# A change to a kernel

A Trainium2 kernel in Tile. Each change is traced through the code before it is run; then its result is given, and at the end why.

## The inputs

From the reference program:

~~~python
D_MODEL = 1024
BATCH = 1
SEQ = 1024
DEPTH = 1
HEAD_DIM = 64
N_Q_HEADS = 8
N_KV_HEADS = 2
Q_REP = N_Q_HEADS // N_KV_HEADS
ATTN_WIDTH = N_Q_HEADS * HEAD_DIM
KV_WIDTH = N_KV_HEADS * HEAD_DIM
WINDOW = 128
ATTN_BLOCK = 128
N_GMLP_GROUPS = 8
GMLP_WIDTH = D_MODEL - ATTN_WIDTH
GMLP_GROUP_DIM = GMLP_WIDTH // N_GMLP_GROUPS
CHUNK = 128
MIX_WIDTH = ATTN_WIDTH + GMLP_WIDTH
IN_WIDTH = ATTN_WIDTH + 2 * KV_WIDTH + 2 * GMLP_WIDTH
N_EXPERTS = 32
TOP_K = 4
D_FF = D_MODEL
SWIGLU_LIMIT = 7.0
SWIGLU_ALPHA = 1.702
MOE_BLOCK = 128
LN_EPS = 1e-5
DEEPNORM_ALPHA = (2.0 * DEPTH) ** 0.25
DEEPNORM_BETA = (8.0 * DEPTH) ** -0.25
NEG_INF = -1e30
kernel_name = "hybrid_swa_sink_gmlp_moe_deepnorm"
~~~

The reference program's inputs, by name, type and shape:

~~~text
x: float32 [1, 1024, 1024]
w_in: float32 [1, 1024, 1792]
b_in: float32 [1, 1792]
sinks: float32 [1, 8]
ln_v_g: float32 [1, 512]
ln_v_b: float32 [1, 512]
w_spatial: float32 [1, 8, 128, 128]
b_spatial: float32 [1, 8, 128]
w_out: float32 [1, 1024, 1024]
b_out: float32 [1, 1024]
ln1_g: float32 [1, 1024]
ln1_b: float32 [1, 1024]
w_router: float32 [1, 1024, 32]
b_router: float32 [1, 32]
w_gate: float32 [1, 32, 1024, 1024]
b_gate: float32 [1, 32, 1024]
w_up: float32 [1, 32, 1024, 1024]
b_up: float32 [1, 32, 1024]
w_down: float32 [1, 32, 1024, 1024]
b_down: float32 [1, 32, 1024]
ln2_g: float32 [1, 1024]
ln2_b: float32 [1, 1024]
~~~

## The kernel

This version passes the check below. Parts that the changes do not touch are left out, as marked.

~~~python
import math
from contextlib import ExitStack
import concourse.bass as bass
import concourse.tile as tile
from concourse import mybir
from concourse._compat import with_exitstack
F32 = mybir.dt.float32
F32R = mybir.dt.float32r
F16 = mybir.dt.float16
I32 = mybir.dt.int32
AF = mybir.ActivationFunctionType
OP = mybir.AluOpType
AX = mybir.AxisListType
PSUM = bass.MemoryType.PSUM
DRAM = bass.MemoryType.DRAM
S, D, NB = 1024, 1024, 8
ALPHA = 2.0 ** 0.25
EPS = 1e-5
NEG = -1e30
SENT = -3.0e38
BIG = 3.0e38
NE = 32
LIMIT = 7.0
# ... lines 24 to 37 stand in the diff
    def __init__(self, tc, ctx, a):
        self.tc, self.nc, self.a = tc, tc.nc, a
        self.base = ctx.enter_context(tc.tile_pool(name="base", bufs=1))
        self.dram = ctx.enter_context(tc.tile_pool(name="dram", bufs=1, space=DRAM))
    def consts(self):
        nc, p, a = self.nc, self.base, self.a
        self.iden = p.tile([128, 128], F32, name="iden")
        self.amask = p.tile([128, 2, 128], F32, name="amask")
        ones = self.amask[:, 0]
        nc.gpsimd.memset(ones, 1.0)
        nc.gpsimd.affine_select(self.iden, ones, pattern=[[-1, 128]], compare_op=OP.is_equal, fill=0.0,
                                base=0, channel_multiplier=1)
        self.i4 = p.tile([128, 32], F32, name="i4")
        nc.gpsimd.tensor_copy(self.i4, self.iden[:, 0:32])
        for g in range(1, 4):
            nc.gpsimd.tensor_add(self.i4, self.i4, self.iden[:, 32 * g:32 * g + 32])
        self.mhalf = p.tile([128, 8], F32, name="mhalf")
        nc.gpsimd.memset(self.mhalf, -0.5)
        self.iden16 = p.tile([128, 128], F16, name="iden16")
        nc.gpsimd.tensor_copy(self.iden16, self.iden)
        self.ones16 = p.tile([128, 128], F16, name="ones16")
        nc.gpsimd.memset(self.ones16, 1.0)
        self.below = p.tile([128, 128], F16, name="below")
        nc.gpsimd.affine_select(self.below, self.ones16, pattern=[[1, 128]], compare_op=OP.is_gt, fill=0.0,
                                base=0, channel_multiplier=-1)
        self.iota1 = p.tile([128, 256], F16, name="iota1")
        nc.gpsimd.iota(self.iota1, pattern=[[1, 256]], base=1, channel_multiplier=0,
                       allow_small_or_imprecise_dtypes=True)
        self.dummy = p.tile([128, 2], F32, name="dummy")
        nc.gpsimd.iota(self.dummy[:, 0:1], pattern=[[1, 1]], base=S, channel_multiplier=1,
                       allow_small_or_imprecise_dtypes=True)
        nc.gpsimd.tensor_scalar(self.dummy[:, 1:2], self.dummy[:, 0:1], -1.0, None, op0=OP.mult)
        self.tri = p.tile([96, 32], F32, name="tri")
        self.ibd = p.tile([96, 96], F32, name="ibd")
        nc.sync.dma_start(self.ibd, a["slots"])
        for g in range(3):
            gs = slice(32 * g, 32 * g + 32)
# ... lines 75 to 81 left out
        self.ecol = p.tile([32, 1], F16, name="ecol")
        nc.gpsimd.iota(self.ecol, pattern=[[1, 1]], base=0, channel_multiplier=1,
                       allow_small_or_imprecise_dtypes=True)
# ... lines 85 to 89 left out
        self.cum = p.tile([128, NB + 1, NE], F16, name="cum")
        nc.gpsimd.memset(self.cum[:, 0], 0.0)
        self.TS = p.tile([96, NB, 128], F16, name="TS")
        self.FH = p.tile([128, NB], F32, name="FH")
        self.htab = self.dram.tile([S + 128, 2 * D], F16, name="htab")
        self.h32 = self.dram.tile([S + 128, D], F32, name="h32")
        self.acc = self.dram.tile([S + 128, D], F32, name="acc")
    def row(self, pool, name, n, eng=None):
        t = pool.tile([128, n], F32, name=name)
        (eng or self.nc.gpsimd).dma_start(t, self.a[name].to_broadcast([128, n]))
        return t
    def mixer(self):
# ... lines 102 to 105 left out
        self.v = keep.tile([128, NB, 128], F32, name="v")
        self.u = keep.tile([128, 4, S], F32, name="u")
        self.g = keep.tile([128, NB, 512], F32, name="g")
        self.stages()
        with ExitStack() as right:
            def pool(n):
                return right.enter_context(tc.tile_pool(name=n, bufs=1, side="right"))
            self.pl = pool("pl")
            with ExitStack() as main:
                self.px, self.pwt = (main.enter_context(tc.tile_pool(name=n, bufs=1, side="right")) for n in ("px", "pwt"))
# ... lines 116 to 124 stand in the diff
        px, pl, pwt, prw, ps = self.px, self.pl, self.pwt, self.prw, self.ps
        nc.gpsimd.memset(self.kbd[0:64, 1], 0.0)
        nc.gpsimd.memset(self.kbd[64:128, 0], 0.0)
        ORD = ["q0", "q1", "k", "g0", "q2", "g1", "q3", "v", "u0", "u1", "u2", "u3"]
        TCOL = {"q0": 0, "q1": 1, "q2": 2, "q3": 3, "k": 4, "v": 5, "u0": 6, "u1": 7, "u2": 8, "u3": 9}
        seq = [(h, pc) for h in range(2) for pc in ORD]
        RW, W, XR, xh, xl = {}, {}, {}, {}, {}
        units = [(i, z) for i, (h, pc) in enumerate(seq) for z in range(1 if pc in TCOL else 2)]
# ... lines 133 to 137 left out
        def split_w(n):
            t = RW.pop(n)
# ... lines 140 to 156 left out
        def t_mm(i):
            h = seq[i][0]
            (wh, wl), = W.pop(i)
            pt = ps.tile([128, 512], F32, name="psp", bufs=2)
# ... lines 161 to 179 left out
                    pv = ps.tile([128, 4, 128], F32, name="pst", bufs=2)
# ... lines 181 to 224 left out
        P = len(ORD)
# ... lines 226 to 304 left out
    def stages(self):
        nc, a, p, ps = self.nc, self.a, self.pk, self.ps
# ... lines 307 to 311 left out
        self.bs = p.tile([128, 4, 128], F32, name="bs")
        P, ST, PT, PS = {}, {}, {}, {}
        MX = self.MX = {}
# ... lines 315 to 356 left out
                    pp = ps.tile([128, 4, 128], F32, name="pst", bufs=2)
# ... lines 358 to 367 left out
            po = PS[b] = ps.tile([128, 4, 128], F32, name="pso", bufs=2)
# ... lines 369 to 374 left out
        def attend_ml(b):
            mh, ml = MX[b]
            nc.vector.tensor_sub(ml[:, 0:4], PS.pop(b), mh[:, 0:4].bitcast(F32))
        def gate(b):
            mh, ml = mixed(b)
            pg = ps.tile([128, 4, 128], F32, name="pso", bufs=2)
# ... lines 381 to 398 left out
        pt = self.pt = self.left.enter_context(tc.tile_pool(name="pt", bufs=1))
        XB = self.XB = {}
# ... lines 401 to 409 left out
    def weights(self):
        nc, a, pb = self.nc, self.a, self.pb1
        woh = self.woh = [pb.tile([128, 8, 512], F32R, name=f"woh{n}") for n in range(2)]
        wol = self.wol = [pb.tile([128, 8, 512], F32R, name=f"wol{n}") for n in range(2)]
        def wo_split(m):
            w = self.wo[m]
            n, cs = m // 4, slice(128 * (m % 4), 128 * (m % 4) + 128)
            nc.scalar.activation(woh[n][:, :, cs], w, AF.Copy)
            nc.vector.tensor_sub(wol[n][:, :, cs], w, woh[n][:, :, cs].bitcast(F32))
            if m < 3:
                self.wo.append(self.wo_piece(m + 5))
        for m in range(4):
            wo_split(m)
        self.turn(1)
        self.gate(1)
        self.gate_cp(1)
        for m in range(4, 8):
            wo_split(m)
            if m == 4:
                self.load_xb(0)
    def blocks(self):
        nc, a = self.nc, self.a
        pb, pt, ps = self.pb, self.pt, self.ps
        XB, MX = self.XB, self.MX
        woh, wol = self.woh, self.wol
        bout = self.row(pb, "b_out", D, nc.sync)
        l1g = self.row(pb, "ln1_g", D)
        l1b = self.row(pb, "ln1_b", D)
# ... lines 438 to 441 left out
        def xb_mul(b):
            nc.scalar.mul(XB[b], XB[b], ALPHA)
        def xb_add(b):
            nc.gpsimd.tensor_add(XB[b], XB[b], bout)
        def out_mm(b, n):
            mh, ml = MX[b]
            po = PO[b, n] = ps.tile([128, 512], F32, name="psp", bufs=2)
            for k in (4, 5, 6, 7, 0, 1, 2, 3):
                nc.tensor.matmul(po, mh[:, k], woh[n][:, k], start=(k == 4), stop=False)
                nc.tensor.matmul(po, ml[:, k], woh[n][:, k], start=False, stop=False)
                nc.tensor.matmul(po, mh[:, k], wol[n][:, k], start=False, stop=(k == 3))
        def out_add(b, n):
            x = XB[b]
            cs = slice(512 * n, 512 * n + 512)
            nc.vector.tensor_add(x[:, cs], PO.pop((b, n)), x[:, cs])
            if n == 0:
                HT[b] = pb.tile([128, 2, 6], F32, name="bn", bufs=2), pb.tile([128, 4], F32, name="mv", bufs=2)
            nc.vector.bn_stats(HT[b][0][:, n], x[:, cs])
            if n:
                self.scale1(*HT[b])
        def norm1(b):
# ... lines 463 to 472 stand in the diff
            nc.scalar.activation(hi[:, 0], h, AF.Copy, scale=HS)
            nc.vector.scalar_tensor_tensor(hi[:, 1], h, HS, hi[:, 0], op0=OP.mult, op1=OP.subtract,
                                           accum_out=self.FH[:, b:b + 1])
            rows = slice(128 * b, 128 * b + 128)
            nc.sync.dma_start(self.htab[rows], hi.rearrange("p a d -> p (a d)"))
            nc.sync.dma_start(self.h32[rows], h)
            ha = pt.tile([128, D], F32, name="t4k", bufs=3)
# ... lines 480 to 486 stand in the diff
                for c in range(4):
                    k = 4 * n + c
                    nc.tensor.transpose(pp[:, c], h[:, 128 * k:128 * k + 128], self.iden)
                nc.scalar.copy(hT[:, 4 * n:4 * n + 4], pp)
        def route2(b):
            hT = H.pop(b)
            pp = PL[b] = ps.tile([128, 512], F32, name="pst", bufs=2)
            for k in range(8):
                gs = slice(32 * (k % 4), 32 * (k % 4) + 32)
                nc.tensor.matmul(pp[gs, :128], wr[:, k], hT[:, k], start=(k < 4), stop=(k >= 4),
                                 tile_position=(0, 32 * (k % 4)))
        def route2b(b):
            lp = pb.tile([128, 128], F32, name="lp", bufs=1)
            nc.vector.tensor_copy(lp, PL[b][:, :128])
            PL[b] = lp
        def route3(b):
            p2 = ps.tile([128, 512], F32, name="psc", bufs=2)
            nc.tensor.matmul(p2[:, :32], PL.pop(b), self.i4, start=True, stop=True)
            lg = self.LG[:, b, 0:NE]
            nc.vector.tensor_add(lg, p2[:, :32], brow)
            t8 = pb.tile([128, 8], F32, name="t8", bufs=2)
            nc.vector.max(t8, lg)
            gt = pb.tile([128, 44], F32, name="gt", bufs=1)
            nc.vector.tensor_scalar(gt[:, 32:33], t8[:, 0:1], -1.0, None, op0=OP.mult)
            nc.scalar.activation(gt[:, 0:32], lg, AF.Exp, bias=gt[:, 32:33])
            nc.scalar.activation(gt[:, 36:40], t8[:, 0:4], AF.Exp, bias=gt[:, 32:33], accum_out=gt[:, 33:34])
            nc.vector.tensor_copy(self.T8[:, b, 0:4], t8[:, 0:4])
            mr = pb.tile([128, 36], F32, name="mr", bufs=2)
            nc.vector.match_replace(out=mr, in_to_replace=self.T8[:, b], in_values=self.LG[:, b], imm_value=BIG)
            mk = self.M[:, b]
            nc.vector.tensor_scalar(mk, mr[:, 0:NE], 1.0e38, None, op0=OP.is_gt)
            nc.vector.tensor_add(self.cum[:, b + 1], self.cum[:, b], mk)
            TK[b] = gt
        def route4(b):
            gt, mk = TK.pop(b), self.M[:, b]
            p3 = ps.tile([128, 512], F32, name="pst", bufs=2)
            nc.tensor.matmul(p3[:, :32], self.below, mk, start=True, stop=False)
            nc.tensor.matmul(p3[:, :32], self.ones16, self.cum[:, b], start=False, stop=True)
            nc.vector.reciprocal(gt[:, 34:35], gt[:, 33:34])
            nc.vector.scalar_tensor_tensor(gt[:, 0:32], gt[:, 0:32], gt[:, 34:35], mk, op0=OP.mult, op1=OP.mult)
            sk = TK[b] = pb.tile([128, 96], F16, name="sk", bufs=2)
            nc.vector.tensor_copy(sk[:, 32:64], gt[:, 0:32])
            nc.vector.tensor_sub(gt[:, 0:32], gt[:, 0:32], sk[:, 32:64])
            nc.vector.tensor_scalar(sk[:, 64:96], gt[:, 0:32], G2S, None, op0=OP.mult)
            nc.vector.scalar_tensor_tensor(sk[:, 0:32], p3[:, :32], 1.0, mk, op0=OP.add, op1=OP.mult)
        def route5(b):
            p4 = ps.tile([128, 1024], F16, name="pst", bufs=2)
            nc.tensor.transpose(p4[:96, :128], TK.pop(b), self.iden16)
            nc.vector.tensor_copy(self.TS[:, b], p4[:96, :128])
# ... lines 536 to 545 stand in the diff
                for c in (0, 1):
                    do(s.scores_max, b + 1, c)
            do(norm1, b - 1)
            if b:
                do(xb_mul, b)
                do(xb_add, b)
                if b > 1:
                    do(s.attend_ml, b)
            do(route5, b - 3)
            do(route2, b - 2)
            if b:
                for c in (2, 3):
                    do(s.scores_mm, b + 1, c)
                for c in (2, 3):
                    do(s.scores_max, b + 1, c)
                do(s.exps, b + 1)
            do(route2b, b - 2)
            do(norm2, b - 1)
            do(out_mm, b, 0)
            do(out_add, b, 0)
            if b:
                do(s.weigh, b + 1)
            do(norm3, b - 1)
            do(route3, b - 2)
            if b:
                do(s.gate, b + 1)
            if b == 0:
                s.attend_mm(1)
                s.attend_ml(1)
            do(out_mm, b, 1)
            if b:
                do(s.turn, b + 1)
                do(s.gate_cp, b + 1)
            do(route1, b - 1)
            do(out_add, b, 1)
# ... lines 581 to 618 stand in the diff
            if s == NE:
                pieces.append((None, 0, 0))
            prev = [("d", s - 2, 0), ("d", s - 2, 1), ("d", s - 1, 0), ("d", s - 1, 1)]
            for t, (j, hf) in enumerate(((s, 0), (s + 1, 0), (s, 1), (s + 1, 1))):
                if s == NE and t == 2:
                    pieces.append((None, 0, 0))
                for pc in (("g", j, hf), ("u", j, hf), prev[t]):
# ... lines 626 to 636 stand in the diff
            E[j] = nc.sync.value_load(src, min_val=0, max_val=NE - 1)
            BI[j] = self.praw.tile([128, 24], F32, name="bi", bufs=6)
            nc.sync.dma_start(BI[j], a["b_e"][bass.ds(E[j], 1)].rearrange("o p c -> p (o c)"))
        src = a["w_" + kind][bass.ds(E[j], 1), hf].rearrange("o p k c -> p (o k) c")
        for z in range(2):
            w = self.RAW[i, z] = self.praw.tile([128, 4, 512], F32, name="raw", bufs=RB)
            nc.sync.dma_start(w, src[:, 4 * z:4 * z + 4])
    def rank(self):
        nc, p, ps = self.nc, self.pm, self.psr
        self.V = p.tile([128, NB, NE, 4], F16, name="V")
        nc.gpsimd.memset(self.V[:, :, :, 1:2], 1.0)
        nc.gpsimd.iota(self.V[:, :, :, 0:1], pattern=[[128, NB], [0, NE], [0, 1]], base=0, channel_multiplier=1,
                       allow_small_or_imprecise_dtypes=True)
        self.PP = p.tile([128, NB, NE], F16, name="PP")
        w = p.tile([96, 8], F32, name="rkw")
        row = p.tile([128, NE], F32, name="crow")
        tot = p.tile([128, 3, NE], F16, name="tot")
        nc.vector.tensor_copy(tot, self.cum[:, NB:NB + 1].to_broadcast([128, 3, NE]))
        pr = ps.tile([128, 512], F32, name="pr", bufs=2)
# ... lines 656 to 662 left out
        eq = p.tile([96, NE], F32, name="eq")
        nc.vector.scalar_tensor_tensor(eq, row[:96], w[:, 0:1], self.tri, op0=OP.is_equal, op1=OP.mult)
        nc.vector.scalar_tensor_tensor(eq, row[:96], w[:, 0:1], eq, op0=OP.is_gt, op1=OP.add,
                                       accum_out=w[:, 1:2])
        perm = p.tile([96, 96], F16, name="perm")
        nc.vector.tensor_scalar(perm, self.ibd, w[:, 1:2], None, op0=OP.is_equal)
        cnt = p.tile([32, 1], F16, name="cnt")
        nc.vector.tensor_copy(cnt, pr[:32, 65:66])
        pe = ps.tile([128, 512], F32, name="pr", bufs=2)
        nc.tensor.matmul(pe[0:1, 0:32], self.ecol, perm[0:32, 0:32], start=True, stop=True)
        nc.tensor.matmul(pe[0:1, 32:64], cnt, perm[0:32, 0:32], start=True, stop=True)
        self.slot_e = p.tile([1, NE], I32, name="slot_e")
# ... lines 675 to 679 left out
        for j in range(NE):
            nc.gpsimd.memset(self.first[:, j:j + 1], float(CAP[j]))
        nc.gpsimd.tensor_sub(self.over[:, 0:NE], self.slot_c, self.first)
        for g in range(2):
            pv = ps.tile([128, 4, 128], F32, name="pv", bufs=2)
            for i in range(4):
                nc.tensor.matmul(pv[:, i, :96], self.TS[:, 4 * g + i], perm, start=True, stop=True)
            nc.vector.tensor_copy(self.PP[:, 4 * g:4 * g + 4], pv[:, :, 0:32])
# ... lines 688 to 701 stand in the diff
            oh = OH.pop(j)
            pt = ps.tile([128, 512], F32, name="pt", bufs=2)
            for i, (o, m) in enumerate(subs(j)):
                p4 = PT[j, o] = pt[:, 4 * i:4 * i + 4]
                for b in range(NB):
# ... lines 707 to 728 stand in the diff
                XT[j] = pm.tile([128, 2, 8, CAP[j]], F16, name=f"xt{j % 2}", bufs=XB)
            x = XG.pop((j, o))
            for z in range(2):
                pt = XP[j, o, z] = ps.tile([128, 8, 128], F16, name="pt", bufs=2)
                for k in range(8):
                    nc.tensor.transpose(pt[:, k, :m], x[:m, z * D + 128 * k:z * D + 128 * k + 128],
# ... lines 735 to 754 stand in the diff
                for wz, xz in ((0, 0), (0, 1), (1, 0)):
                    nc.tensor.matmul(out, w[:, wz, k, 128 * fc:128 * fc + 128], x[:, xz, k], start=(n == 0), stop=(n == 23))
                    n += 1
        def bc(t, c0, nf, n):
            return t[:, c0:c0 + nf, None].to_broadcast([128, nf, n])
        def groups(j):
            nf = 4 if CAP[j] <= 128 else 2
            return [(f, nf) for f in range(0, 4, nf)]
        def multiply(i):
            kind, j, hf = pieces[i]
            n = CAP[j]
            w = W.pop(i)
            x = (HID if kind == "d" else XT)[j]
            for f, nf in groups(j):
                pt = ps.tile([128, 512], F32, name="p" + kind, bufs=2)
                pt = PG[kind, j, hf, f] = pt[:, :nf * n].rearrange("p (f n) -> p f n", n=n)
                for q in range(nf):
# ... lines 772 to 778 stand in the diff
                nc.vector.scalar_tensor_tensor(out, src, 1.0 / (HS * WS), bc(bi, c, nf, n), op0=OP.mult, op1=OP.add)
        def tmp(nm, n, nf):
            return pm.tile([128, 512], F32, name=nm, bufs=2)[:, :nf * n].rearrange("p (f n) -> p f n", n=n)
        def gate1(j, hf, f, nf):
            n, c = CAP[j], 4 * hf + f
            gv = GV[j, c] = tmp("gv", n, nf)
            evac("g", gv, PG.pop(("g", j, hf, f)), BI[j], c, nf, n)
            nc.vector.tensor_scalar(gv, gv, LIMIT, None, op0=OP.min)
        def gate2(j, c):
            nc.scalar.activation(GV[j, c], GV[j, c], AF.Gelu_apprx_sigmoid)
        def glu1(j, hf, f, nf):
            n, c = CAP[j], 4 * hf + f
            if c == 0:
                HID[j] = pm.tile([128, 2, 8, n], F16, name=f"hid{j % 2}", bufs=2)
            uv = UV[j, c] = tmp("uv", n, nf)
            evac("u", uv, PG.pop(("u", j, hf, f)), BI[j], 8 + c, nf, n)
            nc.vector.tensor_scalar(uv, uv, LIMIT, -LIMIT, op0=OP.min, op1=OP.max)
        def glu3(j, c):
            nc.vector.scalar_tensor_tensor(UV[j, c], UV[j, c], 1.0, GV[j, c], op0=OP.add, op1=OP.mult)
# ... lines 798 to 802 left out
        def down(j, hf, f, nf):
            n = CAP[j]
            c = 4 * hf + f
            if c == 0:
                YT[j] = pm.tile([128, 8, n], F32, name="yt", bufs=1)
            nc.vector.scalar_tensor_tensor(YT[j][:, c:c + nf], PG.pop(("d", j, hf, f)), 1.0 / (ZS * WS),
                                           bc(BI[j], 16 + c, nf, n), op0=OP.mult, op1=OP.add)
        YP = {}
        def turn(j, o, m):
            for g in range(2):
                pt = YP[j, o, g] = ps.tile([128, 4, 128], F32, name="pt", bufs=2)
                for i in range(4):
                    nc.tensor.transpose(pt[:m, i], YT[j][:, 4 * g + i, o:o + m], self.iden)
        def combine(j, o, m):
            y = pm.tile([128, D], F32, name="y", bufs=2)
            for g in range(2):
                nc.scalar.activation(y[:m, 512 * g:512 * g + 512], YP.pop((j, o, g))[:m].rearrange("p a b -> p (a b)"),
                                     AF.Copy, scale=GW[j, o][:m])
            nc.gpsimd.indirect_dma_start(out=self.acc, out_offset=bass.IndirectOffsetOnAxis(ap=IDX[j, o][:m], axis=0),
                                         in_=y[:m], in_offset=None, compute_op=OP.add)
        LA, LD = LALD
        n = len(pieces)
# ... lines 825 to 848 stand in the diff
                        fn(*[{"j": j, "hf": hf, "f": f, "nf": nf, "c": 4 * hf + f}[q] for q in x])
            for st in SEQ[kind]:
                if st == "h0" or st == "h1":
                    for x in sp[int(st[1]):int(st[1]) + 1]:
                        hi(*x)
                elif st == "l0" or st == "l1":
                    for x in sp[int(st[1]):int(st[1]) + 1]:
                        lo(*x)
                elif st == "g1":
                    each("g", gate1, "j", "hf", "f", "nf")
                elif st == "g2":
                    each("g", gate2, "j", "c")
                elif st == "u1":
                    each("u", glu1, "j", "hf", "f", "nf")
                elif st == "u3":
                    each("u", glu3, "j", "c")
                elif st == "u4":
                    each("u", glu4, "j", "c", "nf")
                elif st == "u5":
                    each("u", glu5, "j", "c", "nf")
                elif st == "d1":
                    each("d", down, "j", "hf", "f", "nf")
                else:
                    run(i, st)
            if 0 <= i < n and pieces[i][0]:
                multiply(i)
            run(i, "rows_of")
# ... lines 876 to 896 stand in the diff
            most = pm.tile([1, 1], F32, name="most")
            nc.vector.tensor_scalar(self.over[:, NE:], ok[0:1], -1.0, 1.0, op0=OP.mult, op1=OP.add)
            nc.vector.tensor_reduce(most, self.over, axis=AX.X, op=OP.max)
            nc.vector.tensor_scalar(flag[:, 0:1], most, 0.0, None, op0=OP.max)
            nc.vector.tensor_copy(flag[:, 1:2], self.over[:, NE:])
            some = nc.values_load(flag[0:1, 0:1], min_val=0, max_val=S)
        with tc.If(some > 0):
            with tc.tile_pool(name="rq", bufs=1) as p, tc.tile_pool(name="psq2", bufs=1, space=PSUM) as ps:
                allr = nc.values_load(flag[0:1, 1:2], min_val=0, max_val=1)
                first = p.tile([128, NE], F32, name="firsts")
                for j in range(NE):
                    nc.vector.memset(first[:, j:j + 1], float(CAP[j]))
                nc.vector.tensor_scalar(first, first, ok, None, op0=OP.mult)
                rest = p.tile([1, NE], F32, name="rest")
                nc.vector.tensor_sub(rest, self.slot_c, first[0:1])
                nblk = p.tile([1, NE], I32, name="nblk")
# ... lines 913 to 925 left out
                with tc.For_i(0, NE, 1) as j:
# ... lines 927 to 930 left out
                    at = p.tile([128, 1], F32, name="at")
# ... lines 932 to 943 left out
        nc.vector.tensor_scalar(at, at, 128.0, None, op0=OP.add)
        oh = p.tile([128, NB, 128], F16, name="oh")
        for b in range(NB):
            nc.vector.tensor_scalar(oh[:, b], io, pj[:, b:b + 1], None, op0=OP.is_equal)
        pt = ps.tile([128, 512], F32, name="pa", bufs=1)
# ... lines 949 to 952 left out
        ix = p.tile([128, 1], I32, name="ix")
        nc.vector.scalar_tensor_tensor(t[:, 0:1], t[:, 1:2], self.dummy[:, 1:2], t[:, 0:1], op0=OP.mult, op1=OP.add)
        nc.vector.tensor_scalar(ix, t[:, 0:1], self.dummy[:, 0:1], None, op0=OP.add)
        gw = p.tile([128, 1], F32, name="gw")
        nc.vector.scalar_tensor_tensor(gw, t[:, 3:4], 1.0 / G2S, t[:, 2:3], op0=OP.mult, op1=OP.add)
        x = p.tile([128, D], F32, name="xr")
        nc.gpsimd.indirect_dma_start(out=x, out_offset=None, in_=self.h32,
                                     in_offset=bass.IndirectOffsetOnAxis(ap=ix, axis=0))
# ... lines 961 to 996 left out
        nc.vector.tensor_scalar(y, y, gw, None, op0=OP.mult)
        nc.gpsimd.indirect_dma_start(out=self.acc, out_offset=bass.IndirectOffsetOnAxis(ap=ix, axis=0),
                                     in_=y.rearrange("p a b -> p (a b)"), in_offset=None, compute_op=OP.add)
    BY_DVE = (6, 7)
    def final(self):
# ... lines 1002 to 1004 left out
        mv = p.tile([128, 4, NB], F32, name="mv")
# ... lines 1006 to 1013 left out
        def scale(b):
# ... lines 1015 to 1023 left out
        def add(b):
            if b not in self.BY_DVE:
                nc.gpsimd.tensor_add(x[b], x[b], self.l2b)
            nc.sync.dma_start(a["out"][128 * b:128 * b + 128], x[b])
# ... lines 1028 to 1033 left out
    def scale1(self, st, mv):
        nc = self.nc
        nc.vector.bn_aggr(mv[:, 0:2], st)
        nc.vector.tensor_scalar(mv[:, 1:2], mv[:, 1:2], EPS, None, op0=OP.add)
        nc.gpsimd.tensor_tensor(mv[:, 2:3], mv[:, 1:2], self.mhalf[:, 0:1], op=OP.pow)
    def scale2(self, mv):
        self.nc.vector.tensor_scalar(mv[:, 3:4], mv[:, 0:1], mv[:, 2:3], -1.0, op0=OP.mult, op1=OP.mult)
    def run(self):
        tc = self.tc
        with tc.manual_schedule():
            self.consts()
            self.plan()
            self.held = ExitStack()
            self.keep = self.held.enter_context(tc.tile_pool(name="keep", bufs=1, side="right"))
            with ExitStack() as self.left:
                self.pk = self.left.enter_context(tc.tile_pool(name="pk", bufs=1))
                self.ps = self.left.enter_context(tc.tile_pool(name="psx", bufs=1, space=PSUM))
                self.mixer()
# ... lines 1052 to 1057 stand in the diff
                    self.moe()
                self.held.close()
                with tc.tile_pool(name="pf", bufs=1) as self.pf:
                    self.final()
                    self.rescue()
@with_exitstack
def hybrid_layer(ctx, tc, a):
    Layer(tc, ctx, a).run()
def lay(x, w_in, b_in, sinks, ln_v_g, ln_v_b, w_spatial, b_spatial, w_out, b_out, ln1_g, ln1_b, w_router, b_router, w_gate, b_gate,
# ... lines 1067 to 1091 left out
    bias = np.stack([b_gate[0], b_up[0], b_down[0]], 1).reshape(NE, 24, 128)
# ... lines 1093 to 1111 left out
~~~

## The check

Each version is built for the chip and then run in the instruction-level simulator with its race detector on. The run must end, and the outputs must be finite and agree with the reference within bounds. A version can fail by a data race, a semaphore race, a deadlock, NaN or inf, wrong values, a read of memory that it has not written, or a refusal by the build. The simulator fills memory that was never written with NaN and refuses most reads of bytes that still belong to an earlier tile. Tile gives a tile its slot at its first write; tiles of one tag take their slots in the order in which the code first writes them, while other ready work may be reordered; a deadlock over slots is found when the kernel is built. The race detector takes semaphore waits and drains, with what follows from them, as order. Queue order serves between TensorE's matmuls and transposes, except in the row-tile case below; on another engine it does not order a compute instruction's write after an earlier compute instruction's read, whatever the distance. It also counts as data races, when nothing orders them, two engines on one PSUM bank and 32-partition quadrant, reads included; two matmuls from different row tiles of one tiling mode into one bank and quadrant; and two Pool instructions in which different Q7 cores both read or both write the same 16 partitions, the cores being counted from each operand's start partition. A wait on an engine's compute instruction covers its earlier compute instructions. Most reads of SBUF or PSUM bytes last written under another tensor's name are refused, padding included.

## Change 1, to the kernel above

~~~diff
--- before.py
+++ after.py
@@ -24,14 +24,15 @@
 HS, WS, ZS = 2.0 ** 4, 2.0 ** 10, 2.0 ** 8
 G2S = 2.0 ** 11
 CAP = [256, 244, 216, 204, 192, 186, 180, 172, 164, 160, 154, 150, 148, 144, 140, 136,
-       132, 130, 126, 124, 120, 118, 114, 110, 106, 104, 102, 98, 96, 92, 88, 80]
+       132, 130, 126, 124, 120, 118, 114, 110, 106, 104, 102, 98, 96, 92, 94, 84]
 XB, WB, RB, GB, LALD = 1, 3, 6, 4, (2, 4)
-EVA, IXP = "g", 1
-EX = ["combine", "xcopy", "onehot", "gather"]
-SEQ = {"g": ["g1", "h0", "g2", "h1", "l0", "l1"] + EX, "u": ["u1", "h0", "h1", "u3", "l0", "u4", "l1", "u5"] + EX,
-       "d": ["d1", "h0", "h1", "l0", "l1"] + EX, None: ["h0", "h1", "l0", "l1"] + EX}
-PAIRS = [0, 8, 7, 9, 6, 10, 5, 11, 4, 12, 3, 13, 2, 14, 1, 15]
-ORDER = [r for i in PAIRS for r in (i, NE - 1 - i)]
+EX = ["onehot", "gather"]
+SEQ = {"g": ["g1", "combine", "xcopy", "h0", "g2", "h1", "l0", "l1"] + EX,
+       "u": ["u1", "combine", "xcopy", "h0", "h1", "u3", "l0", "u4", "l1", "u5"] + EX,
+       "d": ["d1", "combine", "xcopy", "h0", "h1", "l0", "l1"] + EX,
+       None: ["combine", "xcopy", "h0", "h1", "l0", "l1"] + EX}
+PAIRS = [14, 0, 13, 1, 12, 2, 11, 3, 10, 4, 9, 5, 8, 6, 7]
+ORDER = [31, 30] + [r for i in PAIRS for r in (i, 29 - i)]
 CAP = [CAP[r] for r in ORDER]
 NFL = NE * 12
 class Layer:
@@ -116,9 +117,10 @@
                 raw = ExitStack()
                 self.prw = raw.enter_context(tc.tile_pool(name="prw", bufs=1, side="right"))
                 self.project(raw)
-            self.pb1 = self.left.enter_context(tc.tile_pool(name="pb1", bufs=1))
-            self.weights()
         self.pb = self.left.enter_context(tc.tile_pool(name="pb", bufs=1))
+        self.out = ExitStack()
+        self.pb1 = self.out.enter_context(tc.tile_pool(name="pb1", bufs=1))
+        self.weights()
         self.blocks()
     def project(self, raw):
         tc, nc, a = self.tc, self.nc, self.a
@@ -463,10 +465,22 @@
             x = XB[b]
             st, mv = HT.pop(b)
             self.scale2(mv)
-            nc.scalar.activation(x, x, AF.Identity, scale=mv[:, 2:3], bias=mv[:, 3:4])
-            nc.gpsimd.tensor_mul(x, x, l1g)
+            if b < NB - 1:
+                nc.scalar.activation(x, x, AF.Identity, scale=mv[:, 2:3], bias=mv[:, 3:4])
+                nc.gpsimd.tensor_mul(x, x, l1g)
+                return
+            for n in range(2):
+                cs = slice(512 * n, 512 * n + 512)
+                nc.scalar.activation(x[:, cs], x[:, cs], AF.Identity, scale=mv[:, 2:3], bias=mv[:, 3:4])
         def norm2(b):
-            nc.vector.tensor_add(XB[b], XB[b], l1b)
+            x = XB[b]
+            if b < NB - 1:
+                nc.vector.tensor_add(x, x, l1b)
+                return
+            for n in range(2):
+                cs = slice(512 * n, 512 * n + 512)
+                nc.vector.tensor_mul(x[:, cs], x[:, cs], l1g[:, cs])
+                nc.vector.tensor_add(x[:, cs], x[:, cs], l1b[:, cs])
         def norm3(b):
             h = XB[b]
             hi = pt.tile([128, 2, D], F16, name="t4k", bufs=3)
@@ -480,7 +494,7 @@
             nc.gpsimd.tensor_scalar(ha, h, ALPHA, None, op0=OP.mult)
             nc.sync.dma_start(self.acc[rows], ha)
         def route1(b):
-            h = XB.pop(b)
+            h = XB[b]
             hT = H[b] = pt.tile([128, 8, 128], F32, name="t4k", bufs=3)
             for n in range(2):
                 pp = ps.tile([128, 4, 128], F32, name="psc", bufs=2)
@@ -536,10 +550,10 @@
         s = self
         xb_mul(0)
         xb_add(0)
-        for b in range(NB + 3):
-            def do(f, blk, *x):
-                if 0 <= blk < NB:
-                    f(blk, *x)
+        def do(f, blk, *x):
+            if 0 <= blk < NB:
+                f(blk, *x)
+        for b in range(NB - 1):
             if b:
                 for c in (0, 1):
                     do(s.scores_mm, b + 1, c)
@@ -581,38 +595,150 @@
             if b:
                 do(s.attend_mm, b + 1)
             do(route4, b - 2)
-            if b == NB - 2:
-                self.held.close()
-                self.praw = self.held.enter_context(self.tc.tile_pool(name="praw", bufs=1, side="right"))
-            if b == NB - 1:
-                self.choose(NB - 2)
             do(s.load_xb, b + 1)
+        b = NB - 1
+        self.held.close()
+        self.praw = self.held.enter_context(self.tc.tile_pool(name="praw", bufs=1, side="right"))
+        self.choose(b - 2)
+        norm1(b - 1)
+        xb_mul(b)
+        xb_add(b)
+        s.attend_ml(b)
+        route5(b - 3)
+        route2(b - 2)
+        self.chosen()
+        for i in range(3):
+            self.load(i)
+        route2b(b - 2)
+        norm2(b - 1)
+        out_mm(b, 0)
+        out_add(b, 0)
+        self.ahead(0, b - 2)
+        route1(b - 1)
+        norm3(b - 1)
+        route3(b - 2)
+        out_mm(b, 1)
+        self.out.close()
+        self.pr2 = self.held.enter_context(self.tc.tile_pool(name="pr2", bufs=1, side="right"))
+        route2(b - 1)
+        out_add(b, 1)
+        route2b(b - 1)
+        route4(b - 2)
+        self.hi(0, 0)
+        norm1(b)
+        route3(b - 1)
+        norm2(b)
+        route1(b)
+        self.lo(0, 0)
+        route5(b - 2)
+        route4(b - 1)
+        route2(b)
+        route5(b - 1)
+        self.ahead(b - 2, b)
+        norm3(b)
+        route2b(b)
+        route3(b)
+        self.hi(0, 1)
+        route4(b)
+        route5(b)
+        self.ahead(b, b + 1)
+        self.first_rows()
+        self.lo(0, 1)
+        for z in range(2):
+            self.hi(1, z)
     def choose(self, b):
+        nc, p, ps = self.nc, self.praw, self.ps
+        part = p.tile([128, 3, NE], F16, name="part")
+        nc.vector.tensor_copy(part, self.cum[:, b:b + 1].to_broadcast([128, 3, NE]))
+        w = self.chw = p.tile([96, 4], F32, name="chw")
+        row = p.tile([96, NE], F32, name="chr")
+        pr = ps.tile([128, 512], F32, name="pst", bufs=2)
+        nc.tensor.matmul(pr[:96, :NE], self.ones16[:, :96], part[:, 0], start=True, stop=True)
+        nc.tensor.matmul(pr[:96, 64:65], part.rearrange("p a e -> p (a e)"), self.ones16[:, 0:1], start=True, stop=True)
+        nc.vector.tensor_copy(row, pr[:96, :NE])
+        nc.vector.tensor_copy(w[:, 0:1], pr[:96, 64:65])
+        eq = p.tile([96, NE], F32, name="cheq")
+        nc.vector.scalar_tensor_tensor(eq, row, w[:, 0:1], self.tri, op0=OP.is_equal, op1=OP.mult)
+        nc.vector.scalar_tensor_tensor(eq, row, w[:, 0:1], eq, op0=OP.is_gt, op1=OP.add, accum_out=w[:, 1:2])
+        sel = self.sel = p.tile([96, 3, 2], F16, name="chs")
+        nc.gpsimd.memset(sel, 0.0)
+        for g in range(3):
+            gs = slice(32 * g, 32 * g + 32)
+            for i in range(2):
+                nc.vector.tensor_scalar(sel[gs, g, i:i + 1], w[gs, 1:2], NE - 1.0 - i, None, op0=OP.is_equal)
+    def chosen(self):
         nc, p, ps = self.nc, self.base, self.ps
-        part = self.cum[:, b]
-        w = self.pk.tile([32, 4], F32, name="chw")
-        row = self.pk.tile([32, NE], F32, name="chr")
-        pr = ps.tile([128, 512], F32, name="pst", bufs=2)
-        nc.tensor.matmul(pr[:32, :NE], self.ones16[:, :32], part, start=True, stop=True)
-        nc.tensor.matmul(pr[:32, 64:65], part, self.ones16[:, 0:1], start=True, stop=True)
-        nc.vector.tensor_copy(row, pr[:32, :NE])
-        nc.vector.tensor_copy(w[:, 0:1], pr[:32, 64:65])
-        eq = self.pk.tile([32, NE], F32, name="cheq")
-        nc.vector.scalar_tensor_tensor(eq, row, w[:, 0:1], self.tri[:32], op0=OP.is_equal, op1=OP.mult)
-        nc.vector.scalar_tensor_tensor(eq, row, w[:, 0:1], eq, op0=OP.is_gt, op1=OP.add, accum_out=w[:, 1:2])
-        sel = self.pk.tile([32, 2], F16, name="chs")
-        nc.vector.tensor_scalar(sel[:, 0:1], w[:, 1:2], 0.0, None, op0=OP.is_equal)
-        nc.vector.tensor_scalar(sel[:, 1:2], w[:, 1:2], NE - 1.0, None, op0=OP.is_equal)
+        w, sel = self.chw, self.sel
         pe = ps.tile([128, 512], F32, name="pst", bufs=2)
-        nc.tensor.matmul(pe[0:1, 0:2], self.ecol, sel, start=True, stop=True)
+        nc.tensor.matmul(pe[0:1, 0:2], self.ecol, sel[:32, 0], start=True, stop=True)
         self.early = p.tile([1, 2], I32, name="early")
         nc.vector.tensor_copy(self.early, pe[0:1, 0:2])
-        nc.vector.tensor_sub(w[:, 2:3], sel[:, 0:1], sel[:, 1:2])
+        nc.vector.scalar_tensor_tensor(w[:32, 2:3], sel[:32, 0, 0:1], 2.0, sel[:32, 0, 1:2], op0=OP.mult, op1=OP.add)
         self.bump = p.tile([32, 3, NE], F16, name="bump")
         for g in range(3):
-            nc.vector.tensor_scalar(self.bump[:, g], self.iden[:32, :NE], w[:, 2:3], 2048.0, op0=OP.mult, op1=OP.mult)
-        for i in range(3):
-            self.load(i)
+            nc.vector.tensor_scalar(self.bump[:, g], self.iden[:32, :NE], w[:32, 2:3], -2048.0, op0=OP.mult, op1=OP.mult)
+        p = self.praw
+        self.VE = p.tile([128, NB, 2, 4], F16, name="VE")
+        nc.gpsimd.memset(self.VE[:, :, :, 1:2], 1.0)
+        nc.gpsimd.iota(self.VE[:, :, :, 0:1], pattern=[[128, NB], [0, 2], [0, 1]], base=0, channel_multiplier=1,
+                       allow_small_or_imprecise_dtypes=True)
+        self.PE = p.tile([128, NB, 2], F16, name="PE")
+        self.OHE = p.tile([128, NB, CAP[0] + CAP[1]], F16, name="oh", bufs=1)
+        self.FL = p.tile([128, NFL], F32, name="FL")
+        self.nfl = 0
+        self.W, self.IDX, self.GW, self.XG = {}, {}, {}, {}
+    def ahead(self, b0, b1):
+        nc, n = self.nc, b1 - b0
+        pv = self.ps.tile([128, 4, 128], F32, name="pso", bufs=2)
+        for i in range(n):
+            nc.tensor.matmul(pv[:, i // 4, 8 * (i % 4):8 * (i % 4) + 6], self.TS[:, b0 + i],
+                             self.sel.rearrange("p a e -> p (a e)"), start=True, stop=True)
+        for i in range(0, n, 4):
+            m = min(4, n - i)
+            v = pv[:, i // 4, :8 * m].rearrange("p (b q) -> p b q", q=8)
+            bs = slice(b0 + i, b0 + i + m)
+            nc.vector.tensor_copy(self.PE[:, bs], v[:, :, 0:2])
+            for k in range(2):
+                nc.scalar.copy(self.VE[:, bs, :, 2 + k], v[:, :, 2 + 2 * k:4 + 2 * k])
+        c = 0
+        for j in range(2):
+            nc.vector.tensor_tensor(self.OHE[:, b0:b1, c:c + CAP[j]], self.iota1[:, None, :CAP[j]].to_broadcast([128, n, CAP[j]]),
+                                    self.PE[:, b0:b1, j:j + 1].to_broadcast([128, n, CAP[j]]), op=OP.is_equal)
+            c += CAP[j]
+    def first_rows(self):
+        nc = self.nc
+        pt = self.ps.tile([128, 512], F32, name="pso", bufs=2)
+        c = 0
+        for j in range(2):
+            n = CAP[j]
+            for b in range(NB):
+                nc.tensor.matmul(pt[:n, 4 * j:4 * j + 4], self.OHE[:, b, c:c + n], self.VE[:, b, j], start=(b == 0), stop=(b == NB - 1))
+            c += n
+        for j in range(2):
+            self.index(j, 0, CAP[j], pt[:CAP[j], 4 * j:4 * j + 4], nc.vector)
+            self.gather(j, 0, CAP[j])
+    def index(self, j, o, m, src, v):
+        nc, p = self.nc, self.praw
+        t = p.tile([128, 4], F32, name="ixf", bufs=4)
+        (nc.scalar.copy if v is nc.gpsimd else v.tensor_copy)(t[:m], src)
+        ix = self.IDX[j, o] = p.tile([128, 1], I32, name="ix", bufs=16)
+        v.tensor_scalar(t[:m, 0:1], t[:m, 1:2], self.dummy[:m, 1:2], t[:m, 0:1], op0=OP.mult, op1=OP.add)
+        v.tensor_scalar(ix[:m], t[:m, 0:1], self.dummy[:m, 0:1], None, op0=OP.add)
+        gw = self.GW[j, o] = p.tile([128, 1], F32, name="gw", bufs=16)
+        v.tensor_scalar(gw[:m], t[:m, 3:4], 1.0 / G2S, t[:m, 2:3], op0=OP.mult, op1=OP.add)
+    def gather(self, j, o, m):
+        x = self.XG[j, o] = self.pr2.tile([128, 2 * D], F16, name="xg", bufs=GB)
+        self.nc.gpsimd.indirect_dma_start(out=x[:m], out_offset=None, in_=self.htab,
+                                          in_offset=bass.IndirectOffsetOnAxis(ap=self.IDX[j, o][:m], axis=0))
+    def hi(self, i, z):
+        if z == 0:
+            self.W[i] = self.pr2.tile([128, 2, 8, 512], F16, name="wsp", bufs=WB)
+        self.nc.scalar.activation(self.W[i][:, 0, 4 * z:4 * z + 4], self.RAW[i, z], AF.Copy, scale=WS)
+    def lo(self, i, z):
+        t = self.W[i][:, :, 4 * z:4 * z + 4]
+        self.nc.vector.scalar_tensor_tensor(t[:, 1], self.RAW.pop((i, z)), WS, t[:, 0], op0=OP.mult, op1=OP.subtract,
+                                            accum_out=self.FL[:, self.nfl:self.nfl + 1])
+        self.nfl += 1
     def plan(self):
         pieces, at = self.pieces, self.at = [], {}
         for s in range(0, NE + 2, 2):
@@ -626,11 +752,12 @@
                     if 0 <= pc[1] < NE:
                         at[pc] = len(pieces)
                         pieces.append(pc)
-        self.E, self.BI, self.RAW = {}, {}, {}
+        self.E, self.BI, self.RAW, self.done = {}, {}, {}, set()
     def load(self, i):
         nc, a, E, BI = self.nc, self.a, self.E, self.BI
-        if (i, 0) in self.RAW or not 0 <= i < len(self.pieces) or self.pieces[i][0] is None:
+        if i in self.done or not 0 <= i < len(self.pieces) or self.pieces[i][0] is None:
             return
+        self.done.add(i)
         kind, j, hf = self.pieces[i]
         if j not in E:
             src = self.early[0:1, j:j + 1] if j < 2 else self.slot_e[0:1, j:j + 1]
@@ -688,14 +815,15 @@
             for i in range(2):
                 nc.vector.tensor_copy(self.V[:, 4 * g:4 * g + 4, :, 2 + i], pv[:, :, 32 + 32 * i:64 + 32 * i])
     def moe(self):
-        tc, nc, a, pm, ps = self.tc, self.nc, self.a, self.pw, self.psm
-        IDX, GW, XG, XT, HID, YT = {}, {}, {}, {}, {}, {}
+        tc, nc, a, pm, ps, pmm = self.tc, self.nc, self.a, self.pw, self.psm, self.pm
+        IDX, GW, XG, W = self.IDX, self.GW, self.XG, self.W
+        XT, HID, YT = {}, {}, {}
         def subs(j):
             n = CAP[j]
             return [(0, min(n, 128))] + ([(128, n - 128)] if n > 128 else [])
         def onehot(j):
             n = CAP[j]
-            oh = OH[j] = pm.tile([128, NB, n], F16, name="oh", bufs=1)
+            oh = OH[j] = self.praw.tile([128, NB, n], F16, name="oh", bufs=1)
             nc.vector.tensor_tensor(oh, self.iota1[:, None, :n].to_broadcast([128, NB, n]),
                                     self.PP[:, :, j:j + 1].to_broadcast([128, NB, n]), op=OP.is_equal)
         def rows_of(j):
@@ -707,22 +835,10 @@
                     nc.tensor.matmul(p4[:m], oh[:, b, o:o + m], self.V[:, b, j], start=(b == 0), stop=(b == NB - 1))
         def index(j):
             for o, m in subs(j):
-                t = pm.tile([128, 4], F32, name="ixf", bufs=4)
-                v = nc.gpsimd if IXP else nc.vector
-                if IXP:
-                    nc.scalar.copy(t[:m], PT.pop((j, o))[:m])
-                else:
-                    nc.vector.tensor_copy(t[:m], PT.pop((j, o))[:m])
-                ix = IDX[j, o] = pm.tile([128, 1], I32, name="ix", bufs=16)
-                v.tensor_scalar(t[:m, 0:1], t[:m, 1:2], self.dummy[:m, 1:2], t[:m, 0:1], op0=OP.mult, op1=OP.add)
-                v.tensor_scalar(ix[:m], t[:m, 0:1], self.dummy[:m, 0:1], None, op0=OP.add)
-                gw = GW[j, o] = pm.tile([128, 1], F32, name="gw", bufs=16)
-                v.tensor_scalar(gw[:m], t[:m, 3:4], 1.0 / G2S, t[:m, 2:3], op0=OP.mult, op1=OP.add)
+                self.index(j, o, m, PT.pop((j, o))[:m], nc.gpsimd)
         def gather(j):
             for o, m in subs(j):
-                x = XG[j, o] = pm.tile([128, 2 * D], F16, name="xg", bufs=GB)
-                nc.gpsimd.indirect_dma_start(out=x[:m], out_offset=None, in_=self.htab,
-                                             in_offset=bass.IndirectOffsetOnAxis(ap=IDX[j, o][:m], axis=0))
+                self.gather(j, o, m)
         XP = {}
         def xpose(j, o, m):
             if o == 0:
@@ -735,20 +851,9 @@
                                         self.iden16[:m, :m])
         def xcopy(j, o, m):
             for z in range(2):
-                nc.scalar.copy(XT[j][:, z, :, o:o + m], XP.pop((j, o, z))[:, :, :m])
-        pieces, at, RAW, BI, load = self.pieces, self.at, self.RAW, self.BI, self.load
-        W, OH, PT, PG = {}, {}, {}, {}
-        nfl = [0]
-        self.FL = self.pm.tile([128, NFL], F32, name="FL")
-        def hi(i, z):
-            if z == 0:
-                W[i] = pm.tile([128, 2, 8, 512], F16, name="wsp", bufs=WB)
-            nc.scalar.activation(W[i][:, 0, 4 * z:4 * z + 4], RAW[i, z], AF.Copy, scale=WS)
-        def lo(i, z):
-            t = W[i][:, :, 4 * z:4 * z + 4]
-            nc.vector.scalar_tensor_tensor(t[:, 1], RAW.pop((i, z)), WS, t[:, 0], op0=OP.mult, op1=OP.subtract,
-                                           accum_out=self.FL[:, nfl[0]:nfl[0] + 1])
-            nfl[0] += 1
+                (nc.vector.tensor_copy if j == 0 and z else nc.scalar.copy)(XT[j][:, z, :, o:o + m], XP.pop((j, o, z))[:, :, :m])
+        pieces, at, BI, load, hi, lo = self.pieces, self.at, self.BI, self.load, self.hi, self.lo
+        OH, PT, PG = {}, {}, {}
         def mm(out, w, x, fc):
             n = 0
             for k in range(8):
@@ -772,7 +877,7 @@
                     mm(pt[:, q], w, x, f + q)
         GV, UV = {}, {}
         def evac(k, out, src, bi, c, nf, n):
-            if k in EVA:
+            if k == "g":
                 for q in range(nf):
                     nc.scalar.activation(out[:, q], src[:, q], AF.Identity, scale=1.0 / (HS * WS), bias=bi[:, c + q:c + q + 1])
             else:
@@ -825,24 +930,23 @@
         ev = {}
         for j in range(NE):
             t = at["g", j, 0]
-            for k, (f, d) in enumerate(((onehot, 11), (rows_of, 10), (index, 9), (gather, 8))):
-                ev.setdefault((max(t - d, -6 + k), f.__name__), []).append((f, (j,)))
+            t0 = 3 * j - 9
+            for k, (f, d) in enumerate(((onehot, 11), (rows_of, 10), (index, 9), (gather, 8)) if j > 1 else ()):
+                ev.setdefault((max(t - d, t0 + k), f.__name__), []).append((f, (j,)))
             for q, (o, m) in enumerate(subs(j)):
                 for f in (xpose, xcopy):
-                    ev.setdefault((max(t - 3 + q, -2 + q), f.__name__), []).append((f, (j, o, m)))
+                    ev.setdefault((max(t - 3 + q, q - 2 if j == 0 else 1), f.__name__), []).append((f, (j, o, m)))
                 for f in (turn, combine):
                     ev.setdefault((at["d", j, 1] + 2 + q, f.__name__), []).append((f, (j, o, m)))
         def run(i, *names):
             for nm in names:
                 for f, x in ev.pop((i, nm), []):
                     f(*x)
-        for i in range(LD):
-            load(i)
-        for i in range(-6, n + 4):
+        for i in range(-4, n + 4):
             run(i, "index", "turn", "xpose")
             kind, j, hf = pieces[i - 1] if 0 < i <= n else (None, 0, 0)
             gr = groups(j)
-            sp = [(i + LA, z) for z in range(2)] if 0 <= i + LA < n and pieces[i + LA][0] else []
+            sp = [(i + LA, z) for z in range(2)] if 1 < i + LA < n and pieces[i + LA][0] else []
             def each(k, fn, *x):
                 if kind == k:
                     for f, nf in gr:
@@ -876,21 +980,21 @@
             if i == n - LD - 1:
                 nc.sync.dma_start(self.l2g, a["ln2_g"].to_broadcast([128, D]))
                 nc.sync.dma_start(self.l2b, a["ln2_b"].to_broadcast([128, D]))
-            if i >= 0:
-                load(i + LD)
+            load(i + LD)
+            if i == n - 1:
+                bad = pmm.tile([128, NFL + NB], F32, name="bad")
+                nc.vector.tensor_scalar(bad[:, :NFL], self.FL, 0.0, 0.0, op0=OP.mult, op1=OP.not_equal)
+                nc.vector.tensor_scalar(bad[:, NFL:], self.FH, 0.0, 0.0, op0=OP.mult, op1=OP.not_equal)
+                self.bs = pmm.tile([128, 1], F32, name="bads")
+                nc.vector.tensor_reduce(self.bs, bad, axis=AX.X, op=OP.max)
         assert not ev
     def rescue(self):
         tc, nc, a, pm = self.tc, self.nc, self.a, self.pm
         with tc.tile_pool(name="psq", bufs=1, space=PSUM) as ps:
-            bad = pm.tile([128, NFL + NB], F32, name="bad")
-            nc.vector.tensor_scalar(bad[:, :NFL], self.FL, 0.0, 0.0, op0=OP.mult, op1=OP.not_equal)
-            nc.vector.tensor_scalar(bad[:, NFL:], self.FH, 0.0, 0.0, op0=OP.mult, op1=OP.not_equal)
-            bs = pm.tile([128, 1], F32, name="bads")
-            nc.vector.tensor_reduce(bs, bad, axis=AX.X, op=OP.max)
             on = pm.tile([128, 128], F32, name="onesf")
             nc.gpsimd.memset(on, 1.0)
             pt = ps.tile([128, 512], F32, name="pa", bufs=1)
-            nc.tensor.matmul(pt[:, 0:1], on, bs, start=True, stop=True)
+            nc.tensor.matmul(pt[:, 0:1], on, self.bs, start=True, stop=True)
             ok = pm.tile([128, 1], F32, name="okf")
             nc.vector.tensor_scalar(ok, pt[:, 0:1], 0.5, None, op0=OP.is_lt)
             flag = pm.tile([1, 4], I32, name="flag")
@@ -1052,6 +1156,8 @@
             with tc.tile_pool(name="pm", bufs=1) as self.pm:
                 with tc.tile_pool(name="psr", bufs=1, space=PSUM) as self.psr:
                     self.rank()
+                for z in range(2):
+                    self.lo(1, z)
                 self.l2g = self.pm.tile([128, D], F32, name="l2g")
                 self.l2b = self.pm.tile([128, D], F32, name="l2b")
                 with tc.tile_pool(name="pw", bufs=1) as self.pw, tc.tile_pool(name="psm", bufs=1, space=PSUM) as self.psm:
~~~

### Trace

1. The diff, hunk by hunk.
 - Constants: two CAP entries, `SEQ` order, `PAIRS`/`ORDER`; `EVA`, `IXP` go.
 - Mixer: `pb` now opens before `pb1`; `weights()` runs after the `right` stack closes.
 - `norm1`/`norm2`: block 7 in halves, gain on VectorE. `route1`: no pop of `XB`.
 - Blocks: loop to `NB - 1`, then a written-out tail; pools `praw` and `pr2` on the right.
 - `choose` split; new `chosen`, `ahead`, `first_rows`, `index`, `gather`, `hi`, `lo`. `load` guarded by `done`.
 - `moe`: tags `oh`, `ix`, `gw`, `ixf`, `xg`, `wsp`, `FL` leave `pw`/`pm`; schedule starts at -4.
 - The finite check moves to `i == n - 1`; `lo(1, z)` follows `rank`.

2. Order of ranks. `PAIRS` holds 0..14 once each; `29 - i` gives 15..29; with 31 and 30 that is 32 ranks. CAP[0] = 84, CAP[1] = 94, CAP[2] = 140, CAP[3] = 136. Both early slots fit one 128-row subtile, so `first_rows`, which uses only o = 0, covers `subs`.

3. Mixer. Does `weights()` use something in `pl`, now closed? It reads `self.wo` and calls `wo_piece`, whose pool is in left-out lines; `turn`, `gate`, `gate_cp` are also called from `blocks`, where `right` was already closed. The printed lines do not decide the pool of `wo`. Above `base`, the left stack is pk, pt, pb, pb1, so `self.out.close()` takes the top pool.

4. `pb1` holds four tiles of 16 KiB, 64 KiB. Its last readers are in `out_mm(b, 1)`, issued just before the close. `pr2` needs 3 x 16384 + 4 x 4096 = 65536 bytes: the same. `praw` gains about 7 KiB (oh 4096, FL 1536, small tiles); no total can be formed.

5. Tail for b = 7 against the old trip. `choose(5)` reads `cum[:, 5]`, written by `route3(4)` in trip 6. Closed. `attend_ml(7)` needs `PS[7]` from `attend_mm(7)`, the last trip's `b + 1`. `route1(6)` now precedes `norm3(6)`; `h = XB[b]` no longer pops, so both find it.

6. Slots with few buffers. `gt` (1): route3(5), route4(5), route3(6), route4(6), route3(7), route4(7). Alternating, closed. `lp` (1): route2b and route3 alternate likewise. `sk` (2): sk5 is read by route5(5) before sk6 is made. `pst` (2): pr, PL5, pe, PL6, p3_5, p4_5, p3_6, PL7, p4_6; when p4_6 comes only PL7 is live. `t4k` (3): hi5, ha5, hT5, hT6, hi6, ha6, hT7, hi7, ha7. Is any third predecessor read only later? hT5 is read by route2(5), which precedes ha6; hT6 is read by route2(6), before hi7. No cycle.

7. Block 7 norm. `HT[7]` is complete after `out_add(b, 1)`; `norm1(b)` follows. ScalarE scales each half, then VectorE multiplies by `l1g` and adds `l1b`: the same values.

8. `choose`. `part` viewed as [128, 96] makes 96 counts; `row` is [96, 32]; `self.tri` is [96, 32]. Two `start=True` matmuls share a bank: the Trainium skill's PSUM page says such a start clears bits, not data, and neither group continues. `sel` is memset, then block g gets column i for rank 31 - i. So `early` holds experts of rank 31 and 30.

9. `bump`: w = 2*sel0 + sel1, times -2048: -4096 and -2048, exact in fp16. Counts reach at most 1024, so the final ranks are 31 and 30, matching slots 0 and 1 of `ORDER`. A wrong early guess whose count exceeds the CAP of its slot leaves `over` positive and goes to `rescue`. How `rank` adds `bump` is left out, unchanged.

10. `ahead(0, 5)`: TS of blocks 0..4; `route5(4)` has run in the tail. `ahead(5, 7)` follows route5(5) and route5(6); `ahead(7, 8)` follows route5(7). Output 128 x 6 lies at 8*(i % 4); the fifth goes to `pv[:, 1, 0:6]`, still one 2 KiB bank. The reads take columns 0:2, 2:4, 4:6, never the two unwritten ones. VectorE and ScalarE both read this bank: they read one tile, and the same-bank tracker serialises them.

11. `first_rows`. `OHE` spans 84 + 94 = 178 columns; all 8 blocks were written by the three calls. Groups j = 0 and j = 1 run one after the other, in disjoint columns. `index` reads rows :84 and :94. Gather follows `norm3(7)`, so every htab block is written. The filler of rows S and up is not in the printed lines; the indices of empty slots are the old ones.

12. `index` in moe: `nc.scalar.copy if v is nc.gpsimd` keeps GpSimd off PSUM, provided the engine attribute is one object. The remaining operands are SBUF with fp32 scalars. Legal.

13. moe events. at[g,2,0] = 8: onehot -3, rows_of -2, index -1, gather 0. j = 3 (11): 0, 1, 2, 3. xpose(0) at -2, xpose(1) at 1, before multiply(0) and multiply(2). xg: slots 1, 2 by j = 0, 1; slots 3, 4 by j = 2 at 0; j = 3 at 3 takes those freed at -2 and 1. Closed.

14. `pt` (2): at -2 xpose takes two, xcopy frees them, rows_of follows at the end; index of the next trip reads first. With turn and xpose in one trip, xpose waits for combine, which stands after only `g1`/`u1`/`d1`, work on multiply(i-1). xcopy of j = 2 at i = 5 waits for multiply(5) to leave `xt0`; is multiply(5) behind that ScalarE wait? Its weights were split at i = 3, and its PSUM slot was freed earlier, so no.

15. Raw (6): loads 0..2 fill it. load(3) at i = -1 takes piece 0's slots, released by `lo(0, z)`. load(5) at i = 1 follows lo(2) at i = 0. wsp (3): W[3] at i = 1 follows multiply(0). `1 < i + LA` starts at piece 2, so nothing is split twice.

16. `FL`: 32 x 6 x 2 = 384 columns; the last `lo` falls at i <= n - 3, before `bad` at n - 1. FL is read before `held.close()`; `rescue` reads only `self.bs`, in `pm`.

17. Weighing. No printed line shows a fault. The riskiest new access is the early one-hot and gather path; `ahead(b, b + 1)` before `first_rows()`, after `norm3(b)`, closes it. What remains is unseen: the pool of `wo`, the space in `praw`. A pass is the forecast.

Verdict before the run: it passes the check (chance of passing: 69 in 100).

### Result

The version passed the check.

## Why change 1 passed

A near version read memory that it had not written, or went out of bounds:

~~~text
RuntimeError: Attempt to read data for sbuf tensor wsp_3458 (id: 382) accessed memory that's potentially conflicting with
  - wol0_1672 (line 415, id: 195)
~~~

From that version to this one:

~~~diff
--- before.py
+++ after.py
@@ -1157,4 +1157,6 @@
                 with tc.tile_pool(name="psr", bufs=1, space=PSUM) as self.psr:
                     self.rank()
+                for z in range(2):
+                    self.lo(1, z)
                 self.l2g = self.pm.tile([128, D], F32, name="l2g")
                 self.l2b = self.pm.tile([128, D], F32, name="l2b")
~~~

The place where the version could most easily have broken is piece 1's low half. The tail of `blocks` runs `self.hi(1, z)`, which creates `self.W[1]` and writes only `[:, 0]`. In `moe`, `sp` is limited by `1 < i + LA`, so the main loop splits pieces 2 and up and never completes piece 1. Piece 1 is `("u", 0, 0)`; `multiply(1)` runs `mm`, whose third pass `(1, 0)` reads `w[:, 1]`. Only the added `self.lo(1, z)`, after `self.rank()` and before `self.moe()`, writes those bytes under the name `wsp`.

The near version lacks exactly these two lines. Its message says that a read of `wsp` met bytes that still belong to `wol0`. `pr2` opens just after `self.out.close()` frees `pb1`, the pool of `wol0`. The message does not give the piece, but the two lines write no `wsp` tile other than `W[1]`, so the tile is `W[1]`.

The deciding rule is the check's own: for most reads, the bytes read must be last written under the reading tensor's name, and a half-written tile does not qualify where the read reaches its unwritten half. A chip would probably multiply by stale `wol0` bytes (not run).

The trace in hindsight. The forecast was right, but the step that came nearest, 15, tested only one side: "nothing is split twice". It did not ask whether every piece gets both halves. Step 1 lists that `lo(1, z)` follows `rank`, yet no step ties it to `multiply(1)`.

Step 6 is false: it lists `pst` as "pr, PL5, pe". `route5(b - 3)` takes a `pst` tile for block 4 before `route2(b - 2)`, so the order is pr, p4_4, PL5, pe. It also tests hT6 against the wrong tile: in its own `t4k` list hT6 is the third predecessor of hT7, not of hi7. `route2(b - 1)` stands before `route1(b)`, so that slot is free in time too. The conclusion is unchanged.

Steps 3, 4, 9 and 11 rested partly on left-out lines: the pool of `wo`, the space total, `bump` in `rank`, the filler rows. The pass settles these for the simulator.

To carry over. When a change moves a tile's filling out of a loop and skips those trips in the loop, check that every part of the tile that a later matmul reads has a write under that tile's name, not only that nothing is written twice.
